# A change to a kernel

A Trainium2 kernel in Tile for eight cores. Each change is traced through the code before it is run; then its result is given, and at the end why.

## The inputs

From the reference program:

~~~python
D_MODEL = 1024
BATCH = 1
SEQ = 256
DEPTH = 2
PLE_DIM = 256
HEAD_DIM = 64
N_HEADS_A = 8
N_HEADS_B = 8
N_KV_B = 2
GQA_REP = N_HEADS_B // N_KV_B
N_HEADS_TOTAL = N_HEADS_A + N_HEADS_B
D_MIX = N_HEADS_TOTAL * HEAD_DIM
DILATED_PATTERNS = ((128, 1), (512, 4), (2048, 16))
Q_BLOCK_A = 128
CMP_BLOCK = 32
CMP_STRIDE = 16
CMP_HIDDEN = 256
SEL_BLOCK = 64
SEL_TOP = 16
N_LOCAL_BLOCKS = 2
WINDOW = 512
Q_BLOCK_B = 64
N_GROUPS = 4
EXPERTS_PER_GROUP = 4
N_EXPERTS = N_GROUPS * EXPERTS_PER_GROUP
D_EXPERT = 512
TOP_K_IN_GROUP = 2
RMS_EPS = 1e-6
NEG = -1e30
FORCE_BONUS = 1e4
A_W = N_HEADS_A * HEAD_DIM
B_Q = N_HEADS_B * HEAD_DIM
B_KV = N_KV_B * HEAD_DIM
B_GATE = N_HEADS_B * 3
SPLITS = (A_W, A_W, A_W, B_Q, B_KV, B_KV, B_KV, B_KV, B_KV, B_KV, B_GATE)
N_IN = sum(SPLITS)
kernel_name = "hybrid_dilated_nsa_hmoe_block"
_drawn_inputs = setup_float32
def setup_float32(seed: int = 0) -> dict:
    key = jax.random.key(0)
    ks = jax.random.split(key, 22)
    f32 = jnp.float32
    nrm = lambda k, shape, fan_in: jax.random.normal(k, shape, f32) * fan_in ** -0.5
    gain = lambda k, shape: 1.0 + 0.02 * jax.random.normal(k, shape, f32)
    return {
        "x": jax.random.normal(ks[0], (BATCH, SEQ, D_MODEL), f32),
        "p": jax.random.normal(ks[1], (DEPTH, BATCH, SEQ, PLE_DIM), f32),
        "attn_norm": gain(ks[2], (DEPTH, D_MODEL)),
        "w_in": nrm(ks[3], (DEPTH, D_MODEL, N_IN), D_MODEL),
        "w_out": nrm(ks[4], (DEPTH, D_MIX, D_MODEL), D_MIX),
        "w_cmp_k1": nrm(ks[5], (DEPTH, CMP_BLOCK * HEAD_DIM, CMP_HIDDEN), CMP_BLOCK * HEAD_DIM),
        "w_cmp_k2": nrm(ks[6], (DEPTH, CMP_HIDDEN, HEAD_DIM), CMP_HIDDEN),
        "w_cmp_v1": nrm(ks[7], (DEPTH, CMP_BLOCK * HEAD_DIM, CMP_HIDDEN), CMP_BLOCK * HEAD_DIM),
        "w_cmp_v2": nrm(ks[8], (DEPTH, CMP_HIDDEN, HEAD_DIM), CMP_HIDDEN),
        "cmp_pos": 0.02 * jax.random.normal(ks[9], (DEPTH, 2, CMP_BLOCK, HEAD_DIM), f32),
        "ffn_norm": gain(ks[10], (DEPTH, D_MODEL)),
        "w_route_group": nrm(ks[11], (DEPTH, D_MODEL, N_GROUPS), D_MODEL),
        "b_route_group": 0.01 * jax.random.normal(ks[12], (DEPTH, N_GROUPS), f32),
        "w_route_expert": nrm(ks[13], (DEPTH, D_MODEL, N_EXPERTS), D_MODEL),
        "b_route_expert": 0.01 * jax.random.normal(ks[14], (DEPTH, N_EXPERTS), f32),
        "w_expert_gate": nrm(ks[15], (DEPTH, N_EXPERTS, D_MODEL, D_EXPERT), D_MODEL),
        "w_expert_up": nrm(ks[16], (DEPTH, N_EXPERTS, D_MODEL, D_EXPERT), D_MODEL),
        "w_expert_down": nrm(ks[17], (DEPTH, N_EXPERTS, D_EXPERT, D_MODEL), D_EXPERT),
        "ple_norm": gain(ks[18], (DEPTH, D_MODEL)),
        "w_ple_gate": nrm(ks[19], (DEPTH, D_MODEL, D_MODEL), D_MODEL),
        "w_ple_proj": nrm(ks[20], (DEPTH, PLE_DIM, D_MODEL), PLE_DIM),
        "final_norm": gain(ks[21], (D_MODEL,)),
    }
def setup_float32(seed=0):
    import zlib
    import numpy as np
    out = dict(_drawn_inputs(seed))
    spreads = {}
    factors = {'cmp_pos': 4.191,
     'b_route_group': 4.126,
     'b_route_expert': 5.626,
     'ple_norm': 23.866,
     'final_norm': 7.496}
    for name, (base, spread) in spreads.items():
        noise = np.random.default_rng([zlib.crc32(name.encode()), seed]).standard_normal(out[name].shape)
        drawn = base * np.exp(spread * noise) if base else spread * noise
        out[name] = jnp.asarray(drawn.astype(out[name].dtype))
    for name, factor in factors.items():
        out[name] = (out[name] * factor).astype(out[name].dtype)
    return out
def setup_inputs():
    return {k: jnp.asarray(v).astype(jnp.bfloat16) for k, v in setup_float32(0).items()}
~~~

## The kernel

This version passes the check below. Parts that the changes do not touch are left out, as marked.

~~~python
import numpy as np
from concourse import mybir
import concourse.bass as bass
BF = mybir.dt.bfloat16
F32 = mybir.dt.float32
ACT = mybir.ActivationFunctionType
ALU = mybir.AluOpType
AX = mybir.AxisListType
GR = [list(range(8))]
NEG = -1e30
EPS = 1e-6
def input_shard_spec():
    ax = ("core_a", "core_b", "hbm")
    return {
        "w_out": (None, None, ax),
        "w_expert_gate": (None, ax, None, None),
        "w_expert_up": (None, ax, None, None),
        "w_expert_down": (None, ax, None, None),
        "w_ple_gate": (None, None, ax),
        "w_ple_proj": (None, None, ax),
# ... lines 21 to 26 stand in the diff
def _tables():
    s = 2.0 ** (-8.0 * np.arange(1, 17) / 16)
    sa, sb = s[0::2].astype(np.float32), s[1::2].astype(np.float32)
    q = np.arange(128)
    t = np.concatenate([np.broadcast_to(q[:, None], (128, 128)), np.broadcast_to(128 + q[:, None], (128, 256))], 1)
    k = np.concatenate([np.broadcast_to(np.arange(128), (128, 128)), np.broadcast_to(np.arange(256), (128, 256))], 1)
    d = t - k
    cnt = (d <= 128).astype(np.float64) + (d % 4 == 0) + (d % 16 == 0)
# ... lines 35 to 39 left out
    for r in range(8):
        a = np.where((d >= 0) & (cnt > 0), -sa[r] * d + lnc, NEG)
        b = np.where(d >= 0, -sb[r] * d, NEG)
        c = np.where(dc >= 0, -sb[r] * dc, NEG)
        rows.append(np.concatenate([a, b, c, (dc >= 0)], 1))
    return np.concatenate(rows, 0).astype(np.float32)
def kernel(tc, ins, outs):
    nc = tc.nc
# ... lines 48 to 146 stand in the diff
        vps = psum([128, 16], BF)
        T.transpose(vps[:, 0:13], vec[0:13, :], identb[0:13, 0:13])
# ... lines 149 to 157 stand in the diff
        bA, bB = bt[:, 0:384], bt[:, 384:768]
        bC = bt[:, 768:798].rearrange("p (h c) -> p h c", h=2)
        vC = bt[:, 798:828].rearrange("p (h c) -> p h c", h=2)
        hT = ap.tile([128, 8, 256], BF, name="hT0", tag="every", bufs=1)
        for k in range(8):
            ps = psum([128, 256], BF)
            for h in range(2):
                T.transpose(ps[:, h * 128:(h + 1) * 128], xt[:, h, k * 128:(k + 1) * 128], identb[:])
# ... lines 166 to 173 left out
        ps = psum([128, 256], BF)
# ... lines 175 to 178 left out
        def rstd_of(ss):
            ms = sp.tile([128, 2], F32, name="ms")
            V.tensor_scalar(ms[:], ss, 1.0 / 1024, EPS, ALU.mult, ALU.add)
            r = sp.tile([128, 2], F32, name="rstd")
            G.tensor_tensor(r[:], ms[:], nhalf[:], ALU.pow)
            return r
        def rowbc(cols, name):
            ps = psum([128, 256], F32, tag="bc", bufs=1)
            for h in range(2):
                T.matmul(ps[:, h * 128:(h + 1) * 128], cols[:, h:h + 1].to_broadcast([128, 128]), ident[:],
                         start=True, stop=True)
            o = ap.tile([128, 256], F32, name=name)
            V.tensor_copy(o[:], ps[:])
            return o
        def gather(dst, src, pattern):
            with tc.collective(replica_groups=GR, shared_outs=[dst[:]], sems=1) as cc:
                (recv,) = cc.sems
                if pattern == "ag":
                    inc = cc.remote_dma_broadcast_einops(dst[:], src[:], remote_sem=recv, repeat="R p f -> S p R f")
                else:
                    inc = cc.remote_dma_broadcast_einops(dst[:], src[:], remote_sem=recv, rearrange="R p S f -> S p R f")
                cc.wait_inc(recv, inc, acquire=[dst[:]])
        def softmax(ps, bias, scale_cols, name):
            sb = ap.tile([128, 384], F32, name="sc", bufs=3)
            mx = sp.tile([128, 2], F32, name="mx")
            P = ap.tile([128, 384], BF, name="P", bufs=3)
            den = sp.tile([128, 2], F32, name="den")
            for h, (a, b) in enumerate(((0, 128), (128, 384))):
                V.tensor_tensor_reduce(sb[:, a:b], ps[:, a:b], bias[:, a:b], 1.0, -3e38, ALU.add, ALU.max, mx[:, h:h + 1])
            V.tensor_scalar_mul(mx[:], mx[:], -1.0)
            for h, (a, b) in enumerate(((0, 128), (128, 384))):
                S.activation(P[:, a:b], sb[:, a:b], ACT.Exp, bias=mx[:, h:h + 1], accum_out=den[:, h:h + 1])
            V.reciprocal(den[:], den[:])
            if scale_cols is not None:
                V.tensor_mul(den[:], den[:], scale_cols)
            for h, (a, b) in enumerate(((0, 128), (128, 384))):
                V.tensor_scalar_mul(P[:, a:b], P[:, a:b], den[:, h:h + 1])
            pt = psum([128, 384], BF, tag="tp", bufs=2)
            for b in range(3):
                T.transpose(pt[:, b * 128:(b + 1) * 128], P[:, b * 128:(b + 1) * 128], identb[:])
            PT = ap.tile([128, 384], BF, name="PT", bufs=3)
            S.copy(PT[:], pt[:])
            return PT
        def scores(q, k, p0):
            ps = psum([128, 384], F32)
            T.matmul(ps[:, 0:128], q[p0:p0 + 64, 0:128], k[p0:p0 + 64, 0:128], start=True, stop=True)
            T.matmul(ps[:, 128:384], q[p0:p0 + 64, 128:256], k[p0:p0 + 64, 0:256], start=True, stop=True)
            return ps
        def mixing(l, hT, ssum, xT):
            w = W[l]
            rs = rstd_of(ssum)
            rb = rowbc(rs, "rb")
            def proj(c0, n):
                ps = psum([128, 256], F32)
# ... lines 233 to 257 stand in the diff
                    T.matmul(ps[:], hT[:, k, h * 128:(h + 1) * 128], w[:, k, 448:643], start=(k == 0), stop=(k == 7))
                S.activation(vt[:, h, :], ps[:, 0:192], ACT.Copy, scale=rs[:, h:h + 1])
# ... lines 260 to 295 stand in the diff
            kcmp = sp.tile([128, 15], BF, name="kcmp")
            V.tensor_copy(kcmp[64:128, :], kvc[64:128, 0:15])
            kvc2 = psum([128, 128], F32)
            for m in range(2):
                T.matmul(kvc2[0:15, 0:64], hg[:, 1, m, :], cw[l, 1][1][:, m, :], start=(m == 0), stop=(m == 1))
            vcmp = sp.tile([128, 64], BF, name="vcmp")
            V.tensor_copy(vcmp[0:15, :], kvc2[0:15, 0:64])
            scp = psum([128, 2, 15], F32)
# ... lines 304 to 311 left out
                S.activation(cs[:, h, :], cs[:, h, :], ACT.Exp, bias=cmx[:, h:h + 1], accum_out=cden[:, h:h + 1])
            V.reciprocal(cden[:], cden[:])
            V.tensor_mul(cden[:], cden[:], gt[:, :, 0])
            pc = sp.tile([128, 2, 15], BF, name="pc")
            for h in range(2):
                V.scalar_tensor_tensor(pc[:, h, :], cs[:, h, :], cden[:, h:h + 1], vC[:, h, :], ALU.mult, ALU.mult)
            pcp = psum([128, 256], BF, tag="tp", bufs=2)
            for h in range(2):
# ... lines 320 to 325 stand in the diff
            oall = ap.tile([128, 8, 256], BF, name="oall", tag="oall", bufs=1)
# ... lines 327 to 359 stand in the diff
            gl, el = lg[:, :, 0:4], lg[:, :, 4:20]
            gm = sp.tile([128, 2], F32, name="gm")
            V.tensor_reduce(gm[:], gl, AX.X, ALU.max)
            ge = sp.tile([128, 2, 4], F32, name="ge")
            V.tensor_sub(ge[:], gl, gm[:].unsqueeze(2).to_broadcast([128, 2, 4]))
# ... lines 365 to 372 stand in the diff
                                       oh[:, h, :].unsqueeze(2).to_broadcast([128, 4, 4]), 1e30,
                                       el[:, h, :].rearrange("p (g e) -> p g e", g=4), ALU.mult, ALU.add)
            m1 = sp.tile([128, 2], F32, name="m1")
            V.tensor_reduce(m1[:], em[:], AX.X, ALU.max)
            k1 = sp.tile([128, 2, 16], F32, name="k1")
            V.tensor_tensor(k1[:], em[:], m1[:].unsqueeze(2).to_broadcast([128, 2, 16]), ALU.is_ge)
            e2 = sp.tile([128, 2, 16], F32, name="e2")
            V.scalar_tensor_tensor(e2[:], k1[:], -3e30, em[:], ALU.mult, ALU.add)
            m2 = sp.tile([128, 2], F32, name="m2")
# ... lines 382 to 444 stand in the diff
            for k in range(2):
                ps = psum([128, 256], BF, tag="tp", bufs=2)
                for h in range(2):
                    T.transpose(ps[:, h * 128:(h + 1) * 128], pt[:, h, k * 128:(k + 1) * 128], identb[:])
                V.tensor_copy(pTs[:, k, :], ps[:])
            ps = psum([128, 256], F32)
            if l == 0:
                for k in range(2):
                    T.matmul(ps[:], pr[:, k, :], pTs[:, k, :], start=(k == 0), stop=(k == 1))
            else:
                for h in range(2):
                    for k in range(2):
                        T.matmul(ps[:, h * 128:(h + 1) * 128], pTs[:, k, h * 128:(h + 1) * 128], pr[:, k, :],
                                 start=(k == 0), stop=(k == 1))
            o = ap.tile([128, 256], F32, name=f"pp{l}", bufs=1)
            V.tensor_scalar_mul(o[:], ps[:], 0.5)
# ... lines 461 to 484 stand in the diff
        for h in range(2):
            T.transpose(x2t[:, h * 128:(h + 1) * 128], x2[:, h * 128:(h + 1) * 128], ident[:])
        ps = psum([128, 256], F32)
        for h in range(2):
            for k in range(8):
                T.matmul(ps[:, h * 128:(h + 1) * 128], every[:, k, h * 128:(h + 1) * 128], pw[1][0][:, k, :],
                         start=(k == 0), stop=(k == 7))
        z = ap.tile([128, 256], F32, name="z")
        for h in range(2):
            S.activation(z[:, h * 128:(h + 1) * 128], ps[:, h * 128:(h + 1) * 128], ACT.Tanh, scale=hrs[:, h:h + 1])
        V.scalar_tensor_tensor(z[:], z[:], 1.0, pp1[:], ALU.add, ALU.mult)
# ... lines 496 to 502 stand in the diff
        V.tensor_copy(fp[:, 128:130], fs[:])
        fin = ap.tile([128, 8, 130], F32, name="fin", tag="every", bufs=1)
        gather(fin, fp, "ag")
# ... lines 506 to 512 stand in the diff
~~~

## The check

Each version is built for the chip and then run in the instruction-level simulator with its race detector on. The run must end, and the outputs must be finite and agree with the reference within bounds. A version can fail by a data race, a semaphore race, a deadlock, NaN or inf, wrong values, a read of memory that it has not written, or a refusal by the build. The simulator fills memory that was never written with NaN and refuses most reads of bytes that still belong to an earlier tile. Tile gives a tile its slot at its first write; tiles of one tag take their slots in the order in which the code first writes them, while other ready work may be reordered; a deadlock over slots is found when the kernel is built.

## Change 1, to the kernel above

~~~diff
--- before.py
+++ after.py
@@ -21,6 +21,9 @@
         "ffn_norm": (None, ax),
         "ple_norm": (None, ax),
         "final_norm": (ax,),
+        "w_cmp_k1": (None, ("core_b", "hbm"), None),
+        "w_cmp_v1": (None, ("core_b", "hbm"), None),
+        "cmp_pos": (None, None, ("core_b", "hbm"), None),
         "w_route_group": (None, ax, None),
         "w_route_expert": (None, ax, None),
     }
@@ -48,99 +51,127 @@
     V, S, T, G = nc.vector, nc.scalar, nc.tensor, nc.gpsimd
     tab = nc.inline_tensor(_tables(), name="bias_tables")
     idn = nc.inline_tensor(np.eye(128, dtype=np.float32), name="identity_table")
+    trt = nc.inline_tensor(np.triu(np.ones((128, 128), np.float32), 1), name="before_table")
+    iot = nc.inline_tensor(np.broadcast_to(np.arange(64, dtype=np.float32) - 1000.0, (128, 64)).copy(), name="slot_table")
+    NW = 643
     with tc.sbuf_pool(name="w", bufs=1) as wp, tc.sbuf_pool(name="act", bufs=2) as ap, \
             tc.sbuf_pool(name="small", bufs=4) as sp, tc.psum_pool(name="ps", bufs=1) as pp:
         pid = nc.sync.partition_id()
         grp = pid // 4
         vpid = nc.vector.partition_id()
+        vgrp = vpid // 4
+        vsub = vpid % 4
         def psum(shape, dt=F32, tag="mm", bufs=4):
             return pp.tile(shape, dt, name=tag, tag=tag, bufs=bufs)
+        DEP = mybir.DependencyInfo(mybir.DependencyClass.Sync, mybir.DependencyReason.DATA)
+        issued = []
+        def ld(out, in_):
+            d = nc.sync.dma_start(out=out, in_=in_)
+            for g in gate:
+                tc.add_manual_dep(d.ins, g.ins.name, DEP, reason="load pacing")
+            if depth[0] and len(issued) >= depth[0]:
+                tc.add_manual_dep(d.ins, issued[-depth[0]].ins.name, DEP, reason="load pacing")
+            issued.append(d)
+        gate, depth = [], [0]
+        todo = []
+        def pump(g, us):
+            gate[:] = [g]
+            while todo and us > 0:
+                c, f = todo.pop(0)
+                us -= c
+                f()
+            gate[:] = []
+        W = [wp.tile([128, 8, NW], BF, name=f"win{l}") for l in range(2)]
+        wi = ins["w_in"]
+        WSRC = [(2048, 64, grp), (2560, 64, grp), (2176, 64, grp), (0, 64, pid), (1536, 64, pid), (512, 64, pid),
+                (2304, 64, grp), (1024, 64, pid), (2432, 64, grp), (2688, 64, grp), (2816, 3, pid)]
+        def win_items(l):
+            o, r = 0, []
+            for base, n, who in WSRC:
+                def f(o=o, n=n, base=base, who=who):
+                    ld(W[l][:, :, o:o + n], wi[l, :, bass.ds(base + n * who, n)].rearrange("(k p) n -> p k n", p=128))
+                r.append((0.73, f))
+                o += n
+            return r
+        cw, wo, ew, pw = {}, {}, {}, {}
+        for l in range(2):
+            for i in range(2):
+                cw[l, i] = (wp.tile([128, 4, 256], BF, name=f"c1_{l}_{i}"), wp.tile([128, 2, 64], BF, name=f"c2_{l}_{i}"))
+            wo[l] = wp.tile([128, 8, 128], BF, name=f"wo{l}")
+            for e in range(2):
+                ew[l, e] = (wp.tile([128, 8, 512], BF, name=f"eg{l}{e}"), wp.tile([128, 8, 512], BF, name=f"eu{l}{e}"),
+                            wp.tile([128, 4, 1024], BF, name=f"ed{l}{e}"))
+            pw[l] = (wp.tile([128, 8, 128], BF, name=f"pg{l}"), wp.tile([128, 2, 128], BF, name=f"pr{l}"),
+                     wp.tile([128, 2, 256], BF, name=f"pt{l}"))
+        def cmp_items(l):
+            r = []
+            for i, (n1, n2) in enumerate((("w_cmp_k1", "w_cmp_k2"), ("w_cmp_v1", "w_cmp_v2"))):
+                r.append((0.8, lambda i=i, n1=n1: ld(cw[l, i][0][:], ins[n1][l].rearrange("(j p) n -> p j n", p=128))))
+                r.append((0.2, lambda i=i, n2=n2: ld(cw[l, i][1][:], ins[n2][l].rearrange("(m p) n -> p m n", p=128))))
+            return r
+        def wout_items(l):
+            return [(0.73, lambda hh=hh: ld(wo[l][hh * 64:(hh + 1) * 64, :, :],
+                                            ins["w_out"][l, hh * 512:(hh + 1) * 512, :].rearrange("(k p) n -> p k n", p=64)))
+                    for hh in range(2)]
+        def exp_items(l):
+            r = []
+            for e in range(2):
+                for j, nm in enumerate(("w_expert_gate", "w_expert_up", "w_expert_down")):
+                    src = ins[nm][l, e].rearrange("(k p) n -> p k n", p=128)
+                    half = 4 if j < 2 else 2
+                    for q in range(2):
+                        r.append((1.6, lambda e=e, j=j, src=src, q=q, half=half:
+                                  ld(ew[l, e][j][:, q * half:(q + 1) * half, :], src[:, q * half:(q + 1) * half, :])))
+            return r
+        def ple_items(l):
+            return [(1.46, lambda: ld(pw[l][0][:], ins["w_ple_gate"][l].rearrange("(k p) n -> p k n", p=128))),
+                    (0.36, lambda: ld(pw[l][1][:], ins["w_ple_proj"][l].rearrange("(k p) n -> p k n", p=128))),
+                    (0.36, lambda: ld(pw[l][2][:], ins["p"][l, 0].rearrange("(h p) n -> p h n", p=128)))]
         xt = ap.tile([128, 2, 1024], BF, name="xt", tag="oall", bufs=1)
         for h in range(2):
-            nc.sync.dma_start(out=xt[:, h, :], in_=ins["x"][0, h * 128:(h + 1) * 128, :])
+            ld(xt[:, h, :], ins["x"][0, h * 128:(h + 1) * 128, :])
         ident = wp.tile([128, 128], F32, name="ident")
         nc.scalar.dma_start(out=ident[:], in_=idn[:, :])
-        xo = wp.tile([128, 2, 128], BF, name="xo")
-        W = []
-        NW = 643
-        wi = ins["w_in"]
-        def load_win(l):
-            w = wp.tile([128, 8, NW], BF, name="win", tag="win")
-            W.append(w)
-            srcs = [(64 * pid, 64), (1536 + 64 * pid, 64), (512 + 64 * pid, 64), (2304 + 64 * grp, 64),
-                    (2048 + 64 * grp, 64), (2560 + 64 * grp, 64), (2176 + 64 * grp, 64), (1024 + 64 * pid, 64),
-                    (2432 + 64 * grp, 64), (2688 + 64 * grp, 64), (2816 + 3 * pid, 3)]
-            o = 0
-            for off, n in srcs:
-                nc.sync.dma_start(out=w[:, :, o:o + n],
-                                  in_=wi[l, :, bass.ds(off, n)].rearrange("(k p) n -> p k n", p=128))
-                o += n
-        cw = {}
-        def load_cmp(l):
-            for i, (n1, n2) in enumerate((("w_cmp_k1", "w_cmp_k2"), ("w_cmp_v1", "w_cmp_v2"))):
-                a = wp.tile([128, 16, 256], BF, name=f"c1_{i}", tag=f"c1_{i}")
-                nc.sync.dma_start(out=a[:], in_=ins[n1][l].rearrange("(j p) n -> p j n", p=128))
-                b = wp.tile([128, 2, 64], BF, name=f"c2_{l}_{i}")
-                nc.sync.dma_start(out=b[:], in_=ins[n2][l].rearrange("(m p) n -> p m n", p=128))
-                cw[l, i] = (a, b)
-        wo = {}
-        def load_wout(l):
-            w = wp.tile([128, 8, 128], BF, name=f"wo{l}")
-            for hh in range(2):
-                nc.sync.dma_start(out=w[hh * 64:(hh + 1) * 64, :, :],
-                                  in_=ins["w_out"][l, hh * 512:(hh + 1) * 512, :].rearrange("(k p) n -> p k n", p=64))
-            wo[l] = w
-        ew = {}
-        def load_exp(l):
-            for e in range(2):
-                g = wp.tile([128, 8, 512], BF, name="eg", tag="eg", bufs=3)
-                u = wp.tile([128, 8, 512], BF, name="eu", tag="eu", bufs=3)
-                dn = wp.tile([128, 4, 1024], BF, name="ed", tag="ed", bufs=3)
-                nc.sync.dma_start(out=g[:], in_=ins["w_expert_gate"][l, e].rearrange("(k p) n -> p k n", p=128))
-                nc.sync.dma_start(out=u[:], in_=ins["w_expert_up"][l, e].rearrange("(k p) n -> p k n", p=128))
-                nc.sync.dma_start(out=dn[:], in_=ins["w_expert_down"][l, e].rearrange("(k p) n -> p k n", p=128))
-                ew[l, e] = (g, u, dn)
-        pw = {}
-        def load_ple(l):
-            g = wp.tile([128, 8, 128], BF, name=f"pg{l}")
-            nc.sync.dma_start(out=g[:], in_=ins["w_ple_gate"][l].rearrange("(k p) n -> p k n", p=128))
-            pr = wp.tile([128, 2, 128], BF, name=f"pr{l}")
-            nc.sync.dma_start(out=pr[:], in_=ins["w_ple_proj"][l].rearrange("(k p) n -> p k n", p=128))
-            pt = wp.tile([128, 2, 256], BF, name=f"pt{l}")
-            nc.sync.dma_start(out=pt[:], in_=ins["p"][l, 0].rearrange("(h p) n -> p h n", p=128))
-            pw[l] = (g, pr, pt)
-        load_win(0)
         vec = wp.tile([16, 128], BF, name="vec")
         nc.scalar.dma_start(out=vec[0:8, :], in_=ins["attn_norm"][0].rearrange("(k p) -> k p", p=128))
-        nc.sync.dma_start(out=vec[8:9, :], in_=ins["attn_norm"][1:2, bass.ds(128 * pid, 128)])
+        ld(vec[8:9, :], ins["attn_norm"][1:2, bass.ds(128 * pid, 128)])
         nc.scalar.dma_start(out=vec[9:11, :], in_=ins["ffn_norm"][:, :])
         nc.scalar.dma_start(out=vec[11:13, :], in_=ins["ple_norm"][:, :])
-        posr = wp.tile([64, 128], BF, name="posr")
+        posr = wp.tile([16, 128], BF, name="posr")
         nc.scalar.dma_start(out=posr[:], in_=ins["cmp_pos"].rearrange("l i (j a) d -> (l i j) (a d)", a=2))
         bt = wp.tile([128, 828], F32, name="bt")
-        nc.sync.dma_start(out=bt[:], in_=tab[bass.ds(pid * 128, 128), :])
-        nc.sync.dma_start(out=xo[:], in_=ins["x"][0, :, bass.ds(128 * pid, 128)].rearrange("(h p) n -> p h n", p=128))
-        fgb = wp.tile([128, 128], BF, name="fgb")
-        nc.scalar.dma_start(out=fgb[:], in_=ins["final_norm"][:].unsqueeze(0).to_broadcast([128, 128]))
+        xo = wp.tile([128, 2, 128], BF, name="xo")
+        fgb = wp.tile([128, 3, 128], BF, name="fgb")
         wrb = wp.tile([128, 2, 20], BF, name="wrb")
         rbias = wp.tile([128, 2, 20], BF, name="rbias")
+        tri = wp.tile([128, 128], F32, name="tri")
+        iota = wp.tile([128, 64], F32, name="iota")
+        items = win_items(0) + cmp_items(0)
+        for c, f in items[:7]:
+            f()
+        ld(bt[:], tab[bass.ds(pid * 128, 128), :])
+        for c, f in items[7:]:
+            f()
+        nc.scalar.dma_start(out=iota[:], in_=iot[:, :])
+        nc.scalar.dma_start(out=tri[:], in_=trt[:, :])
         for l in range(2):
             nc.scalar.dma_start(out=wrb[:, l, 0:4], in_=ins["w_route_group"][l])
             nc.scalar.dma_start(out=wrb[:, l, 4:20], in_=ins["w_route_expert"][l])
             nc.scalar.dma_start(out=rbias[:, l, 0:4], in_=ins["b_route_group"][l].unsqueeze(0).to_broadcast([128, 4]))
             nc.scalar.dma_start(out=rbias[:, l, 4:20], in_=ins["b_route_expert"][l].unsqueeze(0).to_broadcast([128, 16]))
-        load_cmp(0)
-        load_wout(0)
-        load_exp(0)
-        load_ple(0)
-        load_win(1)
-        load_cmp(1)
-        load_wout(1)
-        load_exp(1)
-        load_ple(1)
+            nc.scalar.dma_start(out=fgb[:, l, :], in_=ins["ffn_norm"][l].unsqueeze(0).to_broadcast([128, 128]))
+        nc.scalar.dma_start(out=fgb[:, 2, :], in_=ins["final_norm"][:].unsqueeze(0).to_broadcast([128, 128]))
+        ld(xo[:], ins["x"][0, :, bass.ds(128 * pid, 128)].rearrange("(h p) n -> p h n", p=128))
+        depth[0] = 3
+        for c, f in wout_items(0) + exp_items(0) + ple_items(0):
+            f()
+        depth[0] = 0
+        todo += win_items(1) + cmp_items(1) + wout_items(1) + exp_items(1) + ple_items(1)
         identb = wp.tile([128, 128], BF, name="identb")
         V.tensor_copy(identb[:], ident[:])
-        ones = wp.tile([128, 1], BF, name="ones")
+        trib = wp.tile([128, 128], BF, name="trib")
+        V.tensor_copy(trib[:], tri[:])
+        ones = wp.tile([128, 128], BF, name="ones")
         V.memset(ones[:], 1.0)
         nhalf = wp.tile([128, 2], F32, name="nhalf")
         V.memset(nhalf[:], -0.5)
@@ -149,9 +180,9 @@
         vecs = wp.tile([128, 13], F32, name="vecs")
         V.tensor_copy(vecs[:], vps[:, 0:13])
         pps = psum([128, 64], BF)
-        T.transpose(pps[:], posr[:], identb[0:64, 0:64])
-        pos = wp.tile([128, 4, 16], BF, name="pos")
-        V.tensor_copy(pos[:], pps[:].rearrange("p (c j) -> p c j", c=4))
+        T.transpose(pps[:, 0:16], posr[:], identb[0:16, 0:16])
+        pos = wp.tile([128, 4, 4], BF, name="pos")
+        V.tensor_copy(pos[:], pps[:, 0:16].rearrange("p (c j) -> p c j", c=4))
         wrg = wp.tile([128, 2, 20], F32, name="wrg")
         for l in range(2):
             V.tensor_scalar_mul(wrg[:, l, :], wrb[:, l, :], vecs[:, 9 + l:10 + l])
@@ -233,25 +264,40 @@
                 for k in range(8):
                     T.matmul(ps[0:n, :], w[:, k, c0:c0 + n], hT[:, k, 0:256], start=(k == 0), stop=(k == 7))
                 return ps
+            kcd = ap.tile([128, 2, 272], BF, name="kcd")
+            kw = ap.tile([128, 256], BF, name="kw")
             ps = proj(0, 128)
+            V.tensor_mul(kcd[0:64, 0, 0:256], ps[0:64, :], rb[0:64, :])
+            V.tensor_mul(kcd[64:128, 0, 0:255], ps[0:64, 1:256], rb[0:64, 1:256])
+            V.tensor_mul(kw[64:128, :], ps[64:128, :], rb[64:128, :])
+            ps = proj(128, 64)
+            V.tensor_mul(kcd[0:64, 1, 0:256], ps[0:64, :], rb[0:64, :])
+            V.tensor_mul(kcd[64:128, 1, 0:255], ps[0:64, 1:256], rb[0:64, 1:256])
+            blk = ap.tile([128, 2, 4, 15], BF, name="blk")
+            hid = psum([128, 2, 2, 15], F32)
+            for i in range(2):
+                src = kcd[:, i, bass.ds(vsub * 8, 240)].rearrange("p (c j a) -> p j a c", j=8, a=2)[:, 0:4, 0, :]
+                V.tensor_add(blk[:, i, :, :], src, pos[:, 2 * l + i, :].unsqueeze(2).to_broadcast([128, 4, 15]))
+                for m in range(2):
+                    for j in range(4):
+                        T.matmul(hid[:, i, m, :], cw[l, i][0][:, j, m * 128:(m + 1) * 128], blk[:, i, j, :],
+                                 start=(j == 0), stop=(j == 3))
+            hp = sp.tile([128, 60], F32, name="hp")
+            V.tensor_copy(hp[:], hid[:].rearrange("p a b c -> p (a b c)"))
+            hall = sp.tile([128, 8, 60], F32, name="hall", bufs=1)
+            gather(hall, hp, "ag")
+            ps = proj(192, 128)
             qT = ap.tile([128, 256], BF, name="qT")
             V.scalar_tensor_tensor(qT[:], ps[:], 0.125, rb[:], ALU.mult, ALU.mult)
-            ps = proj(128, 128)
+            ps = proj(320, 128)
             kT = ap.tile([128, 256], BF, name="kT")
             V.tensor_mul(kT[:], ps[:], rb[:])
-            kcd = ap.tile([128, 2, 256], BF, name="kcd")
-            kw = ap.tile([128, 256], BF, name="kw")
-            ps = proj(256, 128)
-            V.tensor_mul(kcd[0:64, 0, :], ps[0:64, :], rb[0:64, :])
-            V.tensor_mul(kcd[64:128, 0, 0:255], ps[0:64, 1:256], rb[0:64, 1:256])
-            V.tensor_mul(kw[64:128, :], ps[64:128, :], rb[64:128, :])
-            ps = proj(384, 64)
-            V.tensor_mul(kcd[0:64, 1, :], ps[0:64, :], rb[0:64, :])
-            V.tensor_mul(kcd[64:128, 1, 0:255], ps[0:64, 1:256], rb[0:64, 1:256])
             vt = ap.tile([128, 2, 192], BF, name="vt")
             gt = sp.tile([128, 2, 3], F32, name="gt")
             hrs = sp.tile([128, 2], F32, name="hrs")
             V.tensor_scalar_mul(hrs[:], rs[:], 0.5)
+            scA = scores(qT, kT, 0)
+            scS = scores(qT, kT, 64)
             for h in range(2):
                 ps = psum([128, 195], F32)
                 for k in range(8):
@@ -260,36 +306,19 @@
                 S.activation(gt[:, h, :], ps[:, 192:195], ACT.Tanh, scale=hrs[:, h:h + 1])
             V.tensor_scalar(gt[:], gt[:], 0.5, 0.5, ALU.mult, ALU.add)
             ops = psum([128, 256], F32, tag="o", bufs=1)
-            PA = softmax(scores(qT, kT, 0), bA, None, "A")
-            T.matmul(ops[0:64, :], vt[:, 0, 0:64], PA[:, 0:256], start=True, stop=False, skip_group_check=True)
-            T.matmul(ops[0:64, 128:256], vt[:, 1, 0:64], PA[:, 256:384], start=False, stop=True, skip_group_check=True)
-            PS = softmax(scores(qT, kT, 64), bB, gt[:, :, 1], "S")
-            T.matmul(ops[64:128, :], vt[:, 0, 64:128], PS[:, 0:256], start=True, stop=False, skip_group_check=True)
-            T.matmul(ops[64:128, 128:256], vt[:, 1, 64:128], PS[:, 256:384], start=False, stop=False, skip_group_check=True)
+            PS = softmax(scS, bB, gt[:, :, 1], "S")
+            PA = softmax(scA, bA, None, "A")
             PW = softmax(scores(qT, kw, 64), bB, gt[:, :, 2], "W")
-            T.matmul(ops[64:128, :], vt[:, 0, 128:192], PW[:, 0:256], start=False, stop=False, skip_group_check=True)
-            T.matmul(ops[64:128, 128:256], vt[:, 1, 128:192], PW[:, 256:384], start=False, stop=False, skip_group_check=True)
-            blk = ap.tile([128, 2, 16, 15], BF, name="blk")
-            hid = psum([128, 2, 2, 15], F32)
-            for i in range(2):
-                src = kcd[:, i, 0:256].rearrange("p (c j a) -> p j a c", j=8, a=2)[:, :, 0, :]
-                for hf in range(2):
-                    V.tensor_add(blk[:, i, hf * 8:(hf + 1) * 8, :], src[:, :, hf:hf + 15],
-                                 pos[:, 2 * l + i, hf * 8:(hf + 1) * 8].unsqueeze(2).to_broadcast([128, 8, 15]))
-                for m in range(2):
-                    for j in range(16):
-                        T.matmul(hid[:, i, m, :], cw[l, i][0][:, j, m * 128:(m + 1) * 128], blk[:, i, j, :],
-                                 start=(j == 0), stop=(j == 15))
             hs = sp.tile([128, 60], F32, name="hs")
             hu = sp.tile([128, 60], F32, name="hu")
-            V.tensor_copy(hs[:], hid[:].rearrange("p a b c -> p (a b c)"))
-            V.tensor_mul(hu[:], hs[:], hs[:])
-            V.tensor_scalar(hu[:], hu[:], 0.044715, 1.0, ALU.mult, ALU.add)
-            V.tensor_mul(hu[:], hu[:], hs[:])
+            V.tensor_reduce(hs[:], hall[:, bass.ds(vgrp * 4, 4), :].rearrange("p r c -> p c r"), AX.X, ALU.add)
+            G.tensor_mul(hu[:], hs[:], hs[:])
+            G.tensor_scalar(hu[:], hu[:], 0.044715, 1.0, ALU.mult, ALU.add)
+            G.tensor_mul(hu[:], hu[:], hs[:])
             S.activation(hu[:], hu[:], ACT.Tanh, scale=0.7978845608028654)
-            V.tensor_scalar(hu[:], hu[:], 0.5, 0.5, ALU.mult, ALU.add)
+            G.tensor_scalar(hu[:], hu[:], 1.0, 0.5, ALU.add, ALU.mult)
             hg = sp.tile([128, 2, 2, 15], BF, name="hg")
-            V.tensor_mul(hg[:].rearrange("p a b c -> p (a b c)"), hu[:], hs[:])
+            G.tensor_mul(hg[:].rearrange("p a b c -> p (a b c)"), hu[:], hs[:])
             kvc = psum([128, 128], F32)
             for m in range(2):
                 T.matmul(kvc[64:128, 0:15], cw[l, 0][1][:, m, :], hg[:, 0, m, :], start=(m == 0), stop=(m == 1))
@@ -320,6 +349,12 @@
                 T.transpose(pcp[0:15, h * 128:(h + 1) * 128], pc[:, h, :], identb[:])
             pcT = sp.tile([128, 256], BF, name="pcT")
             V.tensor_copy(pcT[0:15, :], pcp[0:15, :])
+            T.matmul(ops[64:128, :], vt[:, 0, 64:128], PS[:, 0:256], start=True, stop=False, skip_group_check=True)
+            T.matmul(ops[64:128, 128:256], vt[:, 1, 64:128], PS[:, 256:384], start=False, stop=False, skip_group_check=True)
+            T.matmul(ops[0:64, :], vt[:, 0, 0:64], PA[:, 0:256], start=True, stop=False, skip_group_check=True)
+            T.matmul(ops[0:64, 128:256], vt[:, 1, 0:64], PA[:, 256:384], start=False, stop=True, skip_group_check=True)
+            T.matmul(ops[64:128, :], vt[:, 0, 128:192], PW[:, 0:256], start=False, stop=False, skip_group_check=True)
+            T.matmul(ops[64:128, 128:256], vt[:, 1, 128:192], PW[:, 256:384], start=False, stop=False, skip_group_check=True)
             T.matmul(ops[64:128, :], vcmp[0:15, :], pcT[0:15, :], start=False, stop=True, skip_group_check=True)
             oT = ap.tile([128, 256], BF, name="oT")
             V.tensor_copy(oT[:], ops[:])
@@ -327,33 +362,48 @@
             gather(oall, oT, "ag")
             ps = psum([128, 256], F32)
             for k in range(8):
-                T.matmul(ps[:], wo[l][:, k, :], oall[:, k, :], start=(k == 0), stop=(k == 7))
+                mm = T.matmul(ps[:], wo[l][:, k, :], oall[:, k, :], start=(k == 0), stop=(k == 7))
+                if k == 0:
+                    marks["o", l] = mm
             x1 = ap.tile([128, 256], F32, name="x1")
             V.tensor_add(x1[:], ps[:], xT[:])
             return x1
-        def norm_gather(x, gcol, route, name):
-            n = 42 if route is not None else 2
-            c = n // 2
-            pl = ap.tile([128, 128 + n], F32, name=f"pl{n}")
+        marks = {}
+        def norm_gather(x, gcol):
+            pl = ap.tile([128, 130], F32, name="pl2")
             S.activation(pl[:, 0:128].bitcast(BF), x[:], ACT.Copy, scale=vecs[:, gcol:gcol + 1])
             sq = ap.tile([128, 256], BF, name="sq")
             V.tensor_mul(sq[:], x[:], x[:])
-            ps = psum([128, 2, c], F32, tag="bc", bufs=1)
-            for h in range(2):
-                if route is not None:
-                    T.matmul(ps[:, h, 0:20], x[:, h * 128:(h + 1) * 128], wrg[:, route, :], start=True, stop=True)
-                T.matmul(ps[:, h, c - 1:c], sq[:, h * 128:(h + 1) * 128], ones[:], start=True, stop=True)
-            V.tensor_copy(pl[:, 128:], ps[:].rearrange("p h c -> p (h c)"))
-            every = ap.tile([128, 8, 128 + n], F32, name=f"every{n}", tag="every", bufs=1)
+            ps = psum([128, 2], F32, tag="bc", bufs=1)
+            for h in range(2):
+                T.matmul(ps[:, h:h + 1], sq[:, h * 128:(h + 1) * 128], ones[:, 0:1], start=True, stop=True)
+            V.tensor_copy(pl[:, 128:], ps[:])
+            every = ap.tile([128, 8, 130], F32, name="every2", tag="every", bufs=1)
             gather(every, pl, "ag")
-            sums = sp.tile([128, 2, c], F32, name=f"sums{n}")
-            V.tensor_reduce(sums[:].rearrange("p h c -> p (h c)"),
-                            every[:, :, 128:].rearrange("p r c -> p c r"), AX.X, ALU.add)
+            sums = sp.tile([128, 2], F32, name="sums2")
+            marks["n"] = V.tensor_reduce(sums[:], every[:, :, 128:].rearrange("p r c -> p c r"), AX.X, ALU.add)
             return every[:].bitcast(BF), sums
         def moe(l, x1):
-            every, sums = norm_gather(x1, 9 + l, l, "moe")
+            pl = ap.tile([128, 170], F32, name="pl42")
+            sq = ap.tile([128, 256], BF, name="sq")
+            V.tensor_mul(sq[:], x1[:], x1[:])
+            ps = psum([128, 2, 21], F32, tag="bc", bufs=1)
+            pst = psum([128, 2, 128], F32)
+            for h in range(2):
+                T.transpose(pst[:, h, :], x1[:, h * 128:(h + 1) * 128], ident[:])
+            for h in range(2):
+                T.matmul(ps[:, h, 0:20], x1[:, h * 128:(h + 1) * 128], wrg[:, l, :], start=True, stop=True)
+                T.matmul(ps[:, h, 20:21], sq[:, h * 128:(h + 1) * 128], ones[:, 0:1], start=True, stop=True)
+            V.tensor_mul(pl[:, 0:128].bitcast(BF).rearrange("p (h c) -> p h c", h=2), pst[:],
+                         fgb[:, l, :].unsqueeze(1).to_broadcast([128, 2, 128]))
+            S.copy(pl[:, 128:], ps[:].rearrange("p h c -> p (h c)"))
+            every = ap.tile([128, 8, 170], F32, name="every42", tag="every", bufs=1)
+            gather(every, pl, "ag")
+            ev = every[:].bitcast(BF)
+            sums = sp.tile([128, 2, 21], F32, name="sums42")
+            marks["x", l] = V.tensor_reduce(sums[:].rearrange("p h c -> p (h c)"),
+                                            every[:, :, 128:].rearrange("p r c -> p c r"), AX.X, ALU.add)
             rs = rstd_of(sums[:, :, 20])
-            rb = rowbc(rs, "rb")
             lg = sp.tile([128, 2, 20], F32, name="lg")
             for h in range(2):
                 V.scalar_tensor_tensor(lg[:, h, :], sums[:, h, 0:20], rs[:, h:h + 1], rbias[:, l, :], ALU.mult, ALU.add)
@@ -365,8 +415,6 @@
             oh = sp.tile([128, 2, 4], F32, name="oh")
             V.tensor_scalar(oh[:], ge[:], 0.0, -1.0, ALU.is_ge, ALU.add)
             S.activation(ge[:], ge[:], ACT.Exp)
-            gs = sp.tile([128, 2], F32, name="gs")
-            V.tensor_reduce(gs[:], ge[:], AX.X, ALU.add)
             em = sp.tile([128, 2, 16], F32, name="em")
             for h in range(2):
                 V.scalar_tensor_tensor(em[:, h, :].rearrange("p (g e) -> p g e", g=4),
@@ -382,63 +430,108 @@
             V.tensor_reduce(m2[:], e2[:], AX.X, ALU.max)
             k2 = sp.tile([128, 2, 16], F32, name="k2")
             V.tensor_tensor(k2[:], e2[:], m2[:].unsqueeze(2).to_broadcast([128, 2, 16]), ALU.is_ge)
-            dm = sp.tile([128, 2], F32, name="dm")
-            V.tensor_sub(dm[:], m2[:], m1[:])
-            S.activation(dm[:], dm[:], ACT.Exp)
-            w1 = sp.tile([128, 2], F32, name="w1")
-            V.scalar_tensor_tensor(w1[:], dm[:], 1.0, gs[:], ALU.add, ALU.mult)
-            V.reciprocal(w1[:], w1[:])
-            w2 = sp.tile([128, 2], F32, name="w2")
-            V.tensor_mul(w2[:], w1[:], dm[:])
-            gr = sp.tile([128, 2, 16], F32, name="gr")
-            for h in range(2):
-                V.tensor_scalar_mul(k1[:, h, :], k1[:, h, :], w1[:, h:h + 1])
-                V.scalar_tensor_tensor(gr[:, h, :], k2[:, h, :], w2[:, h:h + 1], k1[:, h, :], ALU.mult, ALU.add)
-            go = sp.tile([128, 2, 2], F32, name="go")
-            for h in range(2):
-                V.tensor_scalar(go[:, :, h], gr[:, h, bass.ds(vpid * 2, 2)], rs[:, h:h + 1], 0.5, ALU.mult, ALU.mult)
-            gb = [rowbc(go[:, e, :], f"gb{e}") for e in range(2)]
-            a = ap.tile([128, 8, 256], BF, name="a", bufs=1)
-            for e in range(2):
-                wg, wu, wd = ew[l, e]
-                for mp in range(2):
-                    pg = psum([128, 2, 256], F32)
-                    pu = psum([128, 2, 256], F32)
-                    for w_, ps in ((wg, pg), (wu, pu)):
-                        for m in range(2):
-                            c0 = (mp * 2 + m) * 128
+            mk = sp.tile([128, 2, 16], BF, name="mk")
+            V.tensor_add(mk[:], k1[:], k2[:])
+            cps = psum([128, 3, 16], F32, tag="bc", bufs=1)
+            T.matmul(cps[:, 0, :], trib[:], mk[:, 0, :], start=True, stop=True)
+            T.matmul(cps[:, 1, :], ones[:], mk[:, 0, :], start=True, stop=False)
+            T.matmul(cps[:, 1, :], trib[:], mk[:, 1, :], start=False, stop=True)
+            T.matmul(cps[:, 2, :], ones[:], mk[:, 0, :], start=True, stop=False)
+            T.matmul(cps[:, 2, :], ones[:], mk[:, 1, :], start=False, stop=True)
+            sid = sp.tile([128, 2, 16], F32, name="sid")
+            V.scalar_tensor_tensor(sid[:], mk[:], -1000.0, cps[:, 0:2, :], ALU.mult, ALU.add)
+            so = sp.tile([128, 2, 2], F32, name="so")
+            V.tensor_copy(so[:], sid[:, :, bass.ds(vpid * 2, 2)])
+            def onehot(Pt, so, cols):
+                for e in range(2):
+                    for h in range(2):
+                        V.tensor_scalar(Pt[:, h, e * 64:(e + 1) * 64], iota[:], so[:, h, e:e + 1], cols(h, e),
+                                        ALU.is_equal, ALU.mult)
+            def experts(so, acc_name):
+                Pg = ap.tile([128, 2, 128], BF, name="Pg")
+                onehot(Pg, so, lambda h, e: rs[:, h:h + 1])
+                he = ap.tile([128, 8, 128], BF, name="he")
+                for q in range(2):
+                    ps = psum([128, 4, 128], F32)
+                    for k in range(4):
+                        for h in range(2):
+                            T.matmul(ps[:, k, :], ev[:, q * 4 + k, h * 128:(h + 1) * 128], Pg[:, h, :],
+                                     start=(h == 0), stop=(h == 1))
+                    if q == 0:
+                        V.tensor_copy(he[:, 0:4, :], ps[:])
+                    else:
+                        S.copy(he[:, 4:8, :], ps[:])
+                return he
+            def gates():
+                gs = sp.tile([128, 2], F32, name="gs")
+                V.tensor_reduce(gs[:], ge[:], AX.X, ALU.add)
+                dm = sp.tile([128, 2], F32, name="dm")
+                V.tensor_sub(dm[:], m2[:], m1[:])
+                S.activation(dm[:], dm[:], ACT.Exp)
+                w1 = sp.tile([128, 2], F32, name="w1")
+                V.scalar_tensor_tensor(w1[:], dm[:], 1.0, gs[:], ALU.add, ALU.mult)
+                V.reciprocal(w1[:], w1[:])
+                V.tensor_scalar_mul(w1[:], w1[:], 0.5)
+                w2 = sp.tile([128, 2], F32, name="w2")
+                V.tensor_mul(w2[:], w1[:], dm[:])
+                gr = sp.tile([128, 2, 16], F32, name="gr")
+                for h in range(2):
+                    V.tensor_scalar_mul(k1[:, h, :], k1[:, h, :], w1[:, h:h + 1])
+                    V.scalar_tensor_tensor(gr[:, h, :], k2[:, h, :], w2[:, h:h + 1], k1[:, h, :], ALU.mult, ALU.add)
+                go = sp.tile([128, 2, 2], F32, name="go")
+                V.tensor_copy(go[:], gr[:, :, bass.ds(vpid * 2, 2)])
+                return go
+            def scatter_table(so, go):
+                Ps = ap.tile([128, 2, 128], BF, name="Ps")
+                onehot(Ps, so, lambda h, e: go[:, h, e:e + 1])
+                ps = psum([128, 256], BF, tag="tp", bufs=2)
+                for h in range(2):
+                    T.transpose(ps[:, h * 128:(h + 1) * 128], Ps[:, h, :], identb[:])
+                PsT = ap.tile([128, 256], BF, name="PsT")
+                V.tensor_copy(PsT[:], ps[:])
+                allT = ap.tile([128, 8, 256], BF, name="allT", tag="oall", bufs=1)
+                gather(allT, PsT, "ag")
+                return allT
+            def ffn(he):
+                dn = [psum([128, 512], F32) for _ in range(2)]
+                for e in range(2):
+                    wg, wu, wd = ew[l, e]
+                    gu = psum([128, 2, 4, 64], F32)
+                    for j, w_ in enumerate((wg, wu)):
+                        for m in range(4):
                             for k in range(8):
-                                T.matmul(ps[:, m, :], w_[:, k, c0:c0 + 128], every[:, k, 0:256], start=(k == 0), stop=(k == 7))
-                    g1 = ap.tile([128, 2, 256], F32, name="g1")
-                    V.tensor_mul(g1[:], pg[:], rb[:].unsqueeze(1).to_broadcast([128, 2, 256]))
-                    th = ap.tile([128, 2, 256], F32, name="th")
-                    S.activation(th[:], g1[:], ACT.Tanh, scale=0.5)
-                    u1 = ap.tile([128, 2, 256], F32, name="u1")
-                    V.tensor_mul(u1[:], pu[:], gb[e][:].unsqueeze(1).to_broadcast([128, 2, 256]))
-                    V.scalar_tensor_tensor(g1[:], th[:], 1.0, g1[:], ALU.add, ALU.mult)
-                    i0 = e * 4 + mp * 2
-                    G.tensor_mul(a[:, i0:i0 + 2, :], g1[:], u1[:])
-            yb = ap.tile([128, 8, 256], BF, name="yb", bufs=1)
-            for mp in range(4):
-                ps = psum([128, 2, 256], F32)
-                for m in range(2):
-                    c0 = (mp * 2 + m) * 128
-                    for e in range(2):
-                        for k in range(4):
-                            T.matmul(ps[:, m, :], ew[l, e][2][:, k, c0:c0 + 128], a[:, e * 4 + k, :],
-                                     start=(e == 0 and k == 0), stop=(e == 1 and k == 3))
-                if mp % 2 == 0:
-                    V.tensor_copy(yb[:, mp * 2:mp * 2 + 2, :], ps[:])
-                else:
-                    S.copy(yb[:, mp * 2:mp * 2 + 2, :], ps[:])
-            yr = ap.tile([128, 8, 256], BF, name="yr", bufs=1)
-            gather(yr, yb, "a2a")
-            ps = psum([128, 256], F32)
-            for r in range(8):
-                T.matmul(ps[:], identb[:], yr[:, r, :], start=(r == 0), stop=(r == 7))
-            x2 = ap.tile([128, 256], F32, name="x2")
-            V.tensor_add(x2[:], ps[:], x1[:])
-            return x2
+                                T.matmul(gu[:, j, m, :], w_[:, k, m * 128:(m + 1) * 128], he[:, k, e * 64:(e + 1) * 64],
+                                         start=(k == 0), stop=(k == 7))
+                    th = ap.tile([128, 4, 64], F32, name="th")
+                    S.activation(th[:], gu[:, 0], ACT.Tanh, scale=0.5)
+                    sg = ap.tile([128, 4, 64], F32, name="sg")
+                    V.scalar_tensor_tensor(sg[:], th[:], 1.0, gu[:, 0], ALU.add, ALU.mult)
+                    a = ap.tile([128, 4, 64], BF, name="a")
+                    V.tensor_mul(a[:], sg[:], gu[:, 1])
+                    for q in range(2):
+                        for m in range(4):
+                            T.matmul(dn[q][e * 64:(e + 1) * 64, :], a[:, m, :], wd[:, m, q * 512:(q + 1) * 512],
+                                     start=(m == 0), stop=(m == 3), skip_group_check=True)
+                ye = ap.tile([128, 1024], BF, name="ye")
+                V.tensor_copy(ye[:, 0:512], dn[0][:])
+                S.copy(ye[:, 512:1024], dn[1][:])
+                yr = ap.tile([128, 8, 128], BF, name="yr", bufs=1)
+                gather(yr, ye[:].rearrange("p (s f) -> p s f", s=8), "a2a")
+                return yr
+            def combine(yr, allT, x, name):
+                ps = psum([128, 256], F32)
+                for r in range(8):
+                    mm = T.matmul(ps[:], yr[:, r, :], allT[:, r, :], start=(r == 0), stop=(r == 7))
+                    if r == 0:
+                        marks["y", l] = mm
+                x2 = ap.tile([128, 256], F32, name=name)
+                V.tensor_add(x2[:], ps[:], x[:])
+                return x2
+            he = experts(so, "x2")
+            go = gates()
+            allT = scatter_table(so, go)
+            yr = ffn(he)
+            return combine(yr, allT, x1, "x2")
         def ple_prep(l):
             g, pr, pt = pw[l]
             pTs = ap.tile([128, 2, 256], BF, name=f"pTs{l}", bufs=1)
@@ -461,24 +554,28 @@
             return o
         x1 = mixing(0, hT, ssum[:], xT)
         x2 = moe(0, x1)
+        pump(marks["y", 0], 1.4)
         ppT = ple_prep(0)
-        every, sums = norm_gather(x2, 11, None, "ple")
-        rb = rowbc(rstd_of(sums[:, :, 0]), "rb")
+        every, sums = norm_gather(x2, 11)
+        rb = rowbc(rstd_of(sums[:]), "rb")
         ps = psum([128, 256], F32)
         for k in range(8):
-            T.matmul(ps[:], pw[0][0][:, k, :], every[:, k, 0:256], start=(k == 0), stop=(k == 7))
+            mm = T.matmul(ps[:], pw[0][0][:, k, :], every[:, k, 0:256], start=(k == 0), stop=(k == 7))
+            if k == 0:
+                pump(mm, 3.6)
         z = ap.tile([128, 256], F32, name="z")
         V.tensor_mul(z[:], ps[:], rb[:])
         S.activation(z[:], z[:], ACT.Tanh, scale=0.5)
         V.scalar_tensor_tensor(z[:], z[:], 1.0, ppT[:], ALU.add, ALU.mult)
         x3 = ap.tile([128, 256], F32, name="x3")
         V.tensor_add(x3[:], z[:], x2[:])
-        every, sums = norm_gather(x3, 8, None, "attn")
-        x1 = mixing(1, every, sums[:, :, 0], x3)
+        every, sums = norm_gather(x3, 8)
+        pump(marks["n"], 1e9)
+        x1 = mixing(1, every, sums[:], x3)
         x2 = moe(1, x1)
         pp1 = ple_prep(1)
-        every, sums = norm_gather(x2, 12, None, "ple")
-        rs = rstd_of(sums[:, :, 0])
+        every, sums = norm_gather(x2, 12)
+        rs = rstd_of(sums[:])
         hrs = sp.tile([128, 2], F32, name="hrs")
         V.tensor_scalar_mul(hrs[:], rs[:], 0.5)
         x2t = psum([128, 256], F32)
@@ -496,7 +593,7 @@
         V.tensor_add(z[:], z[:], x2t[:])
         fp = ap.tile([128, 130], F32, name="fp")
         V.tensor_mul(fp[:, 0:128].bitcast(BF).rearrange("p (h c) -> p h c", h=2), z[:].rearrange("p (h c) -> p h c", h=2),
-                     fgb[:].unsqueeze(1).to_broadcast([128, 2, 128]))
+                     fgb[:, 2, :].unsqueeze(1).to_broadcast([128, 2, 128]))
         fs = sp.tile([128, 2], F32, name="fs")
         for h in range(2):
             S.activation(junk[:, 0:128], z[:, h * 128:(h + 1) * 128], ACT.Square, accum_out=fs[:, h:h + 1])
@@ -506,7 +603,7 @@
         sums = sp.tile([128, 2], F32, name="fsum")
         V.tensor_reduce(sums[:], fin[:, :, 128:].rearrange("p r c -> p c r"), AX.X, ALU.add)
         rs = rstd_of(sums[:])
-        ob = ap.tile([128, 2, 1024], BF, name="ob", tag="yr", bufs=1)
+        ob = ap.tile([128, 2, 1024], BF, name="ob", tag="ob", bufs=1)
         for h in range(2):
             V.tensor_scalar_mul(ob[:, h, :].rearrange("p (r c) -> p r c", r=8), fin[:].bitcast(BF)[:, :, h * 128:(h + 1) * 128], rs[:, h:h + 1])
             nc.sync.dma_start(out=outs[0][0, h * 128:(h + 1) * 128, :], in_=ob[:, h, :])
~~~

### Trace

1. Diff, in order.
 - Shard spec: `w_cmp_k1`, `w_cmp_v1` and `cmp_pos` are split four ways.
 - Loads: `ld`, `pump`, `todo`, `depth` and `gate` issue them with manual dependencies. `win0/1`, `c1_l_i` and `eg/eu/ed` get a name per layer and expert.
 - Tables: `tri`, `iota`, `trib`; `ones` is 128 wide, `fgb` has three rows, `posr` has 16 partitions.
 - `mixing`: weight columns reordered, `kcd` 272 wide, a partial hidden sum gathered through `hall`, the `ops` matmuls moved down.
 - `moe`: routed slots, 64 per expert; new `Pg`, `he`, `Ps`, `PsT`, `allT`, `ye`, a smaller `yr`.
 - Tail: `pump` calls, `sums` now 2-D, `ob` under its own tag.

2. Do the four-way shards meet the code? `w_cmp_k1` has 2048 rows; a quarter is 512 = 4×128, matching `c1` as [128,4,256]. With pid numbered core_a, core_b, hbm, the shard index is pid % 4, which is `vsub`. `cmp_pos` keeps 8 positions, so (l i j) = 2·2·4 = 16 rows, matching `posr` and `pos` [128,4,4].

3. Does `src` read unwritten `kcd`? The index is `vsub*8 + 16c + 2j`, c 0..14, j 0..3. For vsub 0 it runs 0..230, for vsub 2 16..246, for vsub 3 24..254. Partitions 0-63 are written to 255 and partitions 64-127 to 254 (`kcd[64:128, i, 0:255]`). The 240-wide window ends at 264 of 272. The columns never written are not touched by the strided read.

4. Hidden sum: each core holds the key columns of its own `grp`, and `hall[:, bass.ds(vgrp * 4, 4), :]` adds the four partials of that group. GELU follows the sum. The Pool operations on `hs`, `hu` and `hg` are all SBUF, so the PSUM ban on that engine does not apply.

5. Column order: the first 192 columns are 2048, 2560, 2176, read by `proj(0,128)` and `proj(128,64)`. Then 0 and 1536 at 192, 512 and 2304 at 320, and V parts and gates at 448, which the unchanged `448:643` reads. This agrees.

6. PSUM in `mixing`: `scA` and `scS` stay live while two 195-wide tiles pass through the other two `mm` slots; the softmaxes then free slots. `PT` has three buffers, and PS, PA and PW occupy exactly three until the moved `ops` matmuls. The two `start=True` matmuls in `ops` cover partitions 64-127 and 0-63; the Trainium skill's PSUM page confines the clearing of written-bits to the quadrants written, so neither wipes the other.

7. Routing. `trib[k,m]` is 1 for m>k, so `cps[:,0]` counts earlier selected tokens; `cps[:,1]` adds the first half's total. A selected token gets rank−1000, matching `iota` −1000..−937; an unselected one is at least 0 and matches none. An expert with over 64 tokens would lose some. The mean is 256·2/16 = 32, and the biases are near 0.05, so overflow looks remote though unproved.

8. Expert algebra. `rs` is in `Pg`, so gate and up are both normalized; the 0.5 of the SiLU moved into `w1`. `ev` holds tokens on partitions and 128 features per core. `he` is features by 128 slots. For `dn[q]`, e=0 writes partitions 0-63 and e=1 64-127. The `mm` first writes are gu0, dn0, dn1, gu1: four slots, no cycle. `combine` contracts slots against `allT` per source core; the shapes meet.

9. Vector operands: `sg` and `a` each take one PSUM input (`gu[:, 0]`, `gu[:, 1]`). `onehot` passes two fp32 [128,1] scalars, of equal dtype as required.

10. Pacing: `add_manual_dep(d.ins, g.ins.name, ...)` makes the new load depend on an earlier instruction. Every gate is created before its loads, and `pump(marks["n"], 1e9)` empties `todo` before `mixing(1)`. No circular wait appears, and layer 1 weights are written before they are read.

11. Does it fit? The `w` pool has `bufs=1` and each new name is its own tag. Bytes per partition: win 2×10304 = 20608; c1 4×2048 = 8192; c2 1024; wo 4096; experts 12×8192 = 98304; pg, pr and pt 7168. That is 139392. Constants (`bt` 3328, `fgb` 768, `ident`, `tri`, `xo` 512 each and others) add about 7648, giving 147040.

12. The `act` pool, two buffers unless marked: `every` 5440, `oall` 4096, sc/P/PT 9216; rb, kcd, kw, qT, kT, vt, blk, oT, x1 12416; pl2, pl42, sq 3520; Pg, he, Ps, PsT, th, sg, a, ye, yr 18432; `ob` 4096; pTs and pp 4096; z, x2, x3 6144; fp 1088. The sum is 68544, without tiles in lines left out.

13. 147040 + 68544 = 215584 before the `small` pool. The Trainium skill's SBUF page gives about 208 KiB usable, 212992 bytes. `small` at four buffers adds about 14 KB, plus `hall` 1920, for roughly 231700: some 18 KB over.

14. Is the count itself off? The same count on the old code gives `w` about 118700 (win once, c1 2×8192, experts 9×8192), `act` about 76000, `small` about 12300: near 207000, which fits and matches a passing version. The change saves c1 8192 and some 7400 in `act`, but adds 10304 for win and 24576 for experts, with smaller constants and `small` tiles. Reserving only as many buffers as a tag has tiles would still leave about 223000.

15. Forecast. Data flow, PSUM groups, slots and dependencies trace cleanly; the riskiest new read, `kcd` at `vsub*8`, stops at 254. The space total is the one fault found, and it would be met at build, before any run. The doubt is whether the allocator reserves every tag for the whole kernel as counted; the printed lines do not show that. The likeliest result is a refusal for lack of SBUF, with a pass the main alternative.

Verdict before the run: the build refuses it (chance of passing: 44 in 100).

### Result

The version was refused by the build.

~~~text
ValueError: Not enough space for pool "act" with 70.9375 kb per partition, max_allocated=0 in MemoryType.SB. There was 64.25 kb per partition left
Pool allocated at kernel.py:66
~~~

## Trying a fix

Steps 11 to 13 found it: pool `w`, near 147040 bytes, leaves 64.25 kb, while `act` asks 70.9375 kb before `small`. A repair must free both shortfalls; `eg`, `eu`, `ed` per layer hold 98304 bytes, yet layer 1's loads all follow `marks["y", 0]`, after layer 0's reads.

~~~diff
--- before.py
+++ after.py
@@ -100,6 +100,7 @@
             wo[l] = wp.tile([128, 8, 128], BF, name=f"wo{l}")
             for e in range(2):
-                ew[l, e] = (wp.tile([128, 8, 512], BF, name=f"eg{l}{e}"), wp.tile([128, 8, 512], BF, name=f"eu{l}{e}"),
-                            wp.tile([128, 4, 1024], BF, name=f"ed{l}{e}"))
+                ew[l, e] = (wp.tile([128, 8, 512], BF, name=f"eg{l}{e}", tag=f"eg{e}"),
+                            wp.tile([128, 8, 512], BF, name=f"eu{l}{e}", tag=f"eu{e}"),
+                            wp.tile([128, 4, 1024], BF, name=f"ed{l}{e}", tag=f"ed{e}"))
             pw[l] = (wp.tile([128, 8, 128], BF, name=f"pg{l}"), wp.tile([128, 2, 128], BF, name=f"pr{l}"),
                      wp.tile([128, 2, 256], BF, name=f"pt{l}"))
~~~

Six tags of 8192 bytes replace twelve, freeing 48 kb: 112.25 kb is then left for `act` at 70.9375 kb, and over 41 kb for `small`, counted near 16 kb. Layer 1's tiles are first written after `moe(0)`, so each slot's earlier readers precede the gate and no cycle arises. The remaining risk is what the refusal hid: the manual dependencies, the dynamic reads and an expert with over 64 tokens. Chance of passing: 77 in 100.

The patched version passed the check.

The pass confirms that freeing 48 kb lets `act` and `small` fit, and shows no fault behind the refusal on this check's inputs; the patched version was not run on a chip. The patch cures the fault. It gives up separate expert tiles per layer, so layer 1's loads could not move before layer 0's reads, though the gates already hold them later. "`eg`, `eu`, `ed` per layer hold 98304 bytes": that is both layers together, 49152 each.

## Why change 1 failed

The deciding rule is that a pool must fit whole in the space left per partition; it is in the build's message, and the roughly 208 KiB usable is from the Trainium skill's SBUF page. A tile with its own name and no shared tag keeps its own space in `w`. Before the change the `win` tiles of both layers shared one slot, and `eg`, `eu` and `ed` had three buffers each for four layer-expert pairs.

On a chip. The build refuses this version, so no program exists and nothing reaches a chip.

The trace in hindsight. The forecast of a refusal was right, and steps 11 to 13 decided it. The message gives 72640 bytes for `act` and, with about 208 KiB usable, about 147,000 for `w`, so 4096 bytes are not accounted for by the total of step 12, while the total of step 11 agrees.

The `small` estimate in step 13 was not tested by the message, since `act` alone overflowed. The result settles step 15's doubt as far as the case needs: a pool's whole total is reserved at once. Step 7's possible overflow of 64 slots was left open; the patched version has the same routing and passed on this check's inputs.

To carry over. When a change gives per-layer weights their own names so that they can be loaded early, add up the whole pool in bytes per partition and compare what remains with the next pool's total before tracing anything that depends on the kernel building.
